# A change to a kernel

A Trainium2 kernel in raw Bass. Each change is traced through the code before it is run; then its result is given, and at the end why.

## The inputs

From the reference program:

~~~python
D_MODEL = 1024
BATCH = 1
SEQ = 256
DEPTH = 2
CHUNK = 64
Q_BLOCK = 128
N_MIXERS = 2
ATTN_HEADS = 8
ATTN_HEAD_DIM = D_MODEL // (2 * ATTN_HEADS)
ALIBI_MAX_BIAS = 8.0
MLSTM_INNER = 2 * D_MODEL
MLSTM_HEADS = 4
MLSTM_HEAD_DIM = MLSTM_INNER // MLSTM_HEADS
MLSTM_CONV = 4
QKV_BLOCK = 4
FFN_DENSE = ((8 * D_MODEL // 3 + 127) // 128) * 128
N_EXPERTS = 8
TOP_K = 2
FFN_EXPERT = 7 * D_MODEL // 2
N_ATTN_LAYERS = (DEPTH + 1) // 2
N_MLSTM_LAYERS = DEPTH // 2
NORM_EPS = 1e-6
kernel_name = 'hybrid_diffattn_mlstm_moe_trunk'
_drawn_inputs = setup_inputs
def setup_inputs(seed: int = 0) -> dict:
    key = jax.random.key(seed)
    ks = jax.random.split(key, 32)
    f32 = jnp.float32
    D, NA, NM = D_MODEL, N_ATTN_LAYERS, N_MLSTM_LAYERS
    DI, NH, DA = MLSTM_INNER, MLSTM_HEADS, ATTN_HEAD_DIM
    G = DI // QKV_BLOCK
    def nrm(k, shape, scale):
        return jax.random.normal(k, shape, f32) * scale
    b_gate = jnp.concatenate([nrm(ks[19], (NM, NH), 0.1),
                              jnp.linspace(3.0, 6.0, NH, dtype=f32)[None, :] + nrm(ks[20], (NM, NH), 0.1)], axis=-1)
    return {
        'x': nrm(ks[0], (BATCH, SEQ, D), 1.0),
        'c': nrm(ks[1], (BATCH, D), 1.0),
        'mod_w': nrm(ks[2], (DEPTH, D, 6 * D), D ** -0.5),
        'mod_b': nrm(ks[3], (DEPTH, 6 * D), 0.02),
        'norm_g': 1.0 + nrm(ks[4], (DEPTH, 4, D), 0.05),
        'attn_w_in': nrm(ks[5], (NA, D, 3 * D), D ** -0.5),
        'attn_w_out': nrm(ks[6], (NA, D, D), D ** -0.5),
        'attn_lambda': nrm(ks[7], (NA, 4, DA), 0.1),
        'attn_subln': 1.0 + nrm(ks[8], (NA, 2 * DA), 0.05),
        'ffn_w_gate': nrm(ks[9], (NA, D, FFN_DENSE), D ** -0.5),
        'ffn_w_up': nrm(ks[10], (NA, D, FFN_DENSE), D ** -0.5),
        'ffn_w_down': nrm(ks[11], (NA, FFN_DENSE, D), FFN_DENSE ** -0.5),
        'mlstm_w_in': nrm(ks[12], (NM, D, 2 * DI), D ** -0.5),
        'mlstm_conv_w': nrm(ks[13], (NM, MLSTM_CONV, DI), MLSTM_CONV ** -0.5),
        'mlstm_conv_b': nrm(ks[14], (NM, DI), 0.02),
        'mlstm_w_q': nrm(ks[15], (NM, G, QKV_BLOCK, QKV_BLOCK), QKV_BLOCK ** -0.5),
        'mlstm_w_k': nrm(ks[16], (NM, G, QKV_BLOCK, QKV_BLOCK), QKV_BLOCK ** -0.5),
        'mlstm_w_v': nrm(ks[17], (NM, G, QKV_BLOCK, QKV_BLOCK), QKV_BLOCK ** -0.5),
        'mlstm_w_gate': nrm(ks[18], (NM, 3 * DI, 2 * NH), (3 * DI) ** -0.5),
        'mlstm_b_gate': b_gate,
        'mlstm_skip': 1.0 + nrm(ks[21], (NM, DI), 0.05),
        'mlstm_norm': 1.0 + nrm(ks[22], (NM, DI), 0.05),
        'mlstm_w_out': nrm(ks[23], (NM, DI, D), DI ** -0.5),
        'moe_w_router': nrm(ks[24], (NM, D, N_EXPERTS), D ** -0.5),
        'moe_b_router': nrm(ks[25], (NM, N_EXPERTS), 0.01),
        'moe_w_gate': nrm(ks[26], (NM, N_EXPERTS, D, FFN_EXPERT), D ** -0.5),
        'moe_w_up': nrm(ks[27], (NM, N_EXPERTS, D, FFN_EXPERT), D ** -0.5),
        'moe_w_down': nrm(ks[28], (NM, N_EXPERTS, FFN_EXPERT, D), FFN_EXPERT ** -0.5),
    }
def setup_inputs(seed=0):
    import zlib
    import numpy as np
    out = dict(_drawn_inputs(seed))
    spreads = {}
    factors = {}
    for name, (base, spread) in spreads.items():
        noise = np.random.default_rng([zlib.crc32(name.encode()), seed]).standard_normal(out[name].shape)
        drawn = base * np.exp(spread * noise) if base else spread * noise
        out[name] = __import__('jax').numpy.asarray(drawn.astype(out[name].dtype))
    for name, factor in factors.items():
        out[name] = (out[name] * factor).astype(out[name].dtype)
    return out
~~~

## The kernel

This version passes the check below. Parts that the changes do not touch are left out, as marked.

~~~python
from collections import namedtuple
from contextlib import ExitStack
from functools import partial
import concourse.bass as bass
from concourse import mybir
ALU = mybir.AluOpType
ACT = mybir.ActivationFunctionType
F32 = mybir.dt.float32
I32 = mybir.dt.int32
U32 = mybir.dt.uint32
AX_X = mybir.AxisListType.X
P = 128
D = 1024
KT = D // P
S = 256
TT = S // P
# ... lines 17 to 24 left out
E = 8
FE = 7 * D // 2
# ... lines 27 to 35 left out
SLOTS = 7
SLOT = 4096
WC = 512
DK = SLOT // D
DOWN_CHUNKS = [2, 2, 2, 4, 4, 4, 4]
UB = 4
# ... lines 42 to 59 left out
PLAN = chunk_plan()
# ... lines 61 to 75 left out
EJ = FE // WC
FIRST = E - 1
RANKS = [0] + [(i + 1) // 2 if i % 2 else E - i // 2 for i in range(1, E)]
STEP = WC // P
WIDTHS = [P // 2] + list(range(P, S + 1, 16))
COARSE = [P // 2, P, P + P // 2, S]
HALF = P // 2
THIRD = RANKS.index(3)
GROUPS = [[RANKS.index(r) for r in places] for places in ([1, 3, 5, 7], [2, 4, 6])]
WIDE_WIDTHS = list(range(P, S + 1, 16))
# ... lines 86 to 107 stand in the diff
    for s in range(n + 2):
        if s < n:
            order += [(s, 0), (s, 1)]
        if s >= 2:
            order.append((s - 2, 2))
    return order
CAPS = [[min(S, (2 * S // RANKS[p] + 15) // 16 * 16) for p in places] for places in GROUPS]
ANY_BASE = [0, len(GROUPS[0])]
ANY_UNIT = [0, len(UNITS[0])]
# ... lines 117 to 124 left out
def trunk(nc, a, out):
    with ExitStack() as ctx:
        def sb(name, shape, dt=F32):
            return ctx.enter_context(nc.sbuf_tensor(name, shape, dt))
        def sem(name):
            return ctx.enter_context(nc.semaphore(name))
# ... lines 131 to 136 left out
        ident = sb("ident", [P, P])
# ... lines 138 to 141 left out
        slot_iota = sb("slot_iota", [P, S])
# ... lines 143 to 146 left out
        modc = sb("modc", [P, 2, 48])
        mul_c = sb("mul_c", [P, 4, KT])
# ... lines 149 to 194 left out
        arena = sb("arena", [P, 17712])
        at = [0]
        def area(n, first=None):
            if first is not None:
                at[0] = first
            at[0] += n
            assert at[0] <= 17712, at[0]
            return arena[:, at[0] - n:at[0]]
        xn = area(2048, 0).rearrange("p (t d) -> p t d", t=TT)
# ... lines 204 to 238 left out
        y_sum = area(TT * D).rearrange("p (t d) -> p t d", t=TT)
        logits_T = y_sum[:, 0, 0:S]
        scat_sel = area(2 * TT * S)
        scat = scat_sel[:, 0:TT * S].rearrange("p (t s) -> p t s", t=TT)
        sel = scat_sel[:, TT * S:2 * TT * S].rearrange("p (t s) -> p t s", t=TT)
        selw = area(TT * S).rearrange("p (t s) -> p t s", t=TT)
        pairs = area(2 * E * E).rearrange("p (b i e) -> p b i e", b=2, i=E)
# ... lines 246 to 255 stand in the diff
        yn = area(3 * WC).rearrange("p (i n) -> p i n", i=3)
        scat_w = area(TT * S).rearrange("p (t s) -> p t s", t=TT)
        scat_n = area(3 * S).rearrange("p (i s) -> p i s", i=3)
        assert at[0] <= 13312
        xa = area(KT * 624, 2048).rearrange("p (k s) -> p k s", k=KT)
        ya = area(KT * 624).rearrange("p (k s) -> p k s", k=KT)
        eha = [area(STEP * S).rearrange("p (k s) -> p k s", k=STEP), scat_sel.rearrange("p (k s) -> p k s", k=STEP)]
        assert at[0] <= 13312
        any_flat = xa.rearrange("p k s -> p (k s)")
        any_yw = any_flat[:, 0:TT * D].rearrange("p (t d) -> p t d", t=TT)
# ... lines 266 to 272 stand in the diff
        sel_g = scratch[:, 0:TT * 448].rearrange("p (t s) -> p t s", t=TT)
        ps = ctx.enter_context(nc.psum_tensor("ps", [P, 8, 512], F32))
        cA, cB, cC = 0, P, 2 * P
        conv_w = lambda j, t: vecs[:, cA + j * IT + t:cA + j * IT + t + 1]
        conv_b = lambda t: vecs[:, cA + 64 + t:cA + 65 + t]
        skip = lambda t: vecs[:, cA + 80 + t:cA + 81 + t]
# ... lines 279 to 353 left out
        spread = sem("spread")
# ... lines 355 to 357 left out
        group_sel = sem("group_sel")
        group_gathered = sem("group_gathered")
        group_x = sem("group_x")
        group_selw = sem("group_selw")
        group_turned = sem("group_turned")
        group_scat = sem("group_scat")
        filled = sem("filled")
        silued = sem("silued")
        mulled = sem("mulled")
        turned = sem("turned")
# ... lines 368 to 376 stand in the diff
        any_gathered = sem("any_gathered")
        any_x = sem("any_x")
        any_full = sem("any_full")
        any_silu = sem("any_silu")
        any_hidden = sem("any_hidden")
        any_down = sem("any_down")
        any_added = sem("any_added")
# ... lines 384 to 390 left out
        quarters_spread = sem("quarters_spread")
# ... lines 392 to 413 left out
        order = {(m, f): i for i, (m, f, n, r) in enumerate(PLAN)}
# ... lines 415 to 455 left out
        def sp_program(sp):
# ... lines 457 to 467 left out
            for i, (m, f, n, r) in enumerate(PLAN):
                if i >= SLOTS:
                    sp.wait_ge(*read_by[i - SLOTS])
                dst = slot_down(i % SLOTS, n) if m in ("attn_out", "down", "mlstm_out") else slot_up(i % SLOTS, n)
                sp.dma_start(dst, weights(m, f, n)).then_inc(landed[i % SLOTS], 16)
# ... lines 473 to 476 left out
            for g, places in enumerate(GROUPS):
                members = [sp.value_load(order_e[0:1, p:p + 1], min_val=0, max_val=E - 1) for p in places]
# ... lines 479 to 560 left out
        def act_program(act):
# ... lines 562 to 566 left out
            def squares_x(n, t):
# ... lines 568 to 571 left out
                act.activation(xn[:, t], x[:, t], ACT.Square, accum_out=sq_sum[:, t:t + 1]).then_inc(sq_ready, 1)
            def normed_x(t, powers):
                act.wait_ge(rstd_ready, powers)
                act.activation(xn[:, t], x[:, t], ACT.Copy, scale=rstd[:, t:t + 1]).then_inc(xn_ready, 1)
            def squares_y(n, t):
# ... lines 577 to 580 left out
                act.activation(xn[:, t], y_banks(t), ACT.Square, accum_out=sq_sum[:, t:t + 1]).then_inc(sq_ready, 1)
# ... lines 582 to 595 left out
            act.activation(cond[:, :, 31], c_cols, ACT.Silu).then_inc(cond_ready, 1)
# ... lines 597 to 604 left out
            act.activation(w_router[:, :, 0:E], ps[:, 5, 384:384 + E * KT].rearrange("p (n k) -> p k n", n=E), ACT.Copy).then_inc(tables_ready, 1)
# ... lines 606 to 616 left out
            def move_aT(h):
# ... lines 618 to 620 left out
                act.activation(aT[:, h % 2], ps[:, 4 + h % 2, 0:384], ACT.Copy).then_inc(aT_ready, 1)
# ... lines 622 to 638 left out
            for ft in range(FT):
                act.wait_ge(u_full, u + ft + 1)
                act.activation(hid[:, ft, :], ps[:, (u + ft) % UB, 0:S], ACT.Silu).then_inc(silu_ready, 1)
# ... lines 642 to 650 left out
            for h in range(MH):
# ... lines 652 to 657 left out
                act.activation(z_in(h), z_in(h), ACT.Silu).then_inc(silu_ready, 1)
# ... lines 659 to 663 left out
            act.nop().then_inc(silu_moe, 2)
            act.nop().then_inc(turn_free, 2)
            def expert(e, width):
                tiles, sw = shape_of(width)
                act.wait_ge(scat_full, e + 1)
                act.activation(scat[:, 0:tiles, :],
                               ps[:, 4, 0:tiles * S].rearrange("p (t s) -> p t s", t=tiles), ACT.Copy).then_inc(scat_ready, 1)
                if tiles == 1:
                    for j in range(EJ + 1):
                        if j < EJ:
# ... lines 674 to 676 left out
                            act.activation(hx[0:width, j % 2, 0:WC], ps[0:width, 2 * (j % 2)], ACT.Silu).then_inc(silu_moe, STEP)
                        if j:
                            m = j - 1
                            act.wait_ge(turn_full, step_count(e, m))
                            act.activation(eh[:, STEP * m:STEP * j, 0:width],
                                           ps[:, 6 + m % 2].rearrange("p (c s) -> p c s", c=STEP)[:, :, 0:width],
                                           ACT.Copy).then_inc(turn_free, STEP)
                else:
                    for ft in range(ET):
                        act.wait_ge(step_full, ft_count(e, ft))
                        act.activation(eh[:, ft, 0:width], ps[:, ft % UB, 0:width], ACT.Silu).then_inc(silu_moe, 1)
                    act.nop().then_inc(turn_free, ET)
# ... lines 689 to 694 left out
                ins.then_inc(ye_ready, 1)
            def group(g, slim):
                units = UNITS[g]
                n = len(units)
                columns = lambda u: S if slim and u.member >= SLIM_FROM[g] else WC
                def hidden(u):
# ... lines 701 to 710 stand in the diff
                            act.wait_ge(turned, u.turn - 1)
                        act.activation(hn[0:HALF, u.turn % 2, 0:columns(u)], ps[0:HALF, u.fill % UB, 0:columns(u)],
                                       ACT.Silu).then_inc(silued, 1)
                def turned_hidden(u):
                    act.wait_ge(turned, u.turn + 1)
                    earlier = [v for v in units if not v.wide and v.turn == u.turn - 2]
                    for v in earlier:
                        act.wait_ge(down_full, v.down + v.downs)
                    size = columns(u) // 2
                    act.activation(ehn[:, u.turn % 2].rearrange("p k s -> p (k s)")[:, 0:size], ps[:, 6 + u.turn % 2, 0:size],
                                   ACT.Copy).then_inc(copied, 1)
                for s in range(n + 1):
                    if s < n:
                        hidden(units[s])
                    if s == 0:
                        act.wait_ge(group_turned, g + 1)
                        act.activation(scat_w, ps[:, 4].rearrange("p (t s) -> p t s", t=TT), ACT.Copy)
                        narrow = len(GROUPS[g]) - 1
                        act.activation(scat_n[:, 0:2], ps[:, 5].rearrange("p (i s) -> p i s", i=2), ACT.Copy)\
                            .then_inc(group_scat, 1 if narrow > 2 else 2)
                        if narrow > 2:
# ... lines 732 to 740 stand in the diff
                    v = ANY_UNIT[g] + s
                    for ft in range(STEP):
                        act.wait_ge(any_full, STEP * v + ft + 1)
                        if ft == 0 and s >= 2:
                            act.wait_ge(any_down, STEP * (v - 1))
                        act.activation(eha[v % 2][:, ft], ps[:, ft, 0:S], ACT.Silu).then_inc(any_silu, 1)
                for i, cap in enumerate(CAPS[g]):
                    m = ANY_BASE[g] + i
                    tiles, sw = shape_of(cap)
                    act.wait_ge(any_turned, m + 1)
                    act.activation(any_scat[:, 0:tiles], ps[:, 4, 0:tiles * S].rearrange("p (t s) -> p t s", t=tiles),
                                   ACT.Copy).then_inc(any_scattered, 1)
# ... lines 753 to 763 left out
            for t in range(TT):
                act.wait_ge(moe_done, t + 1)
                act.activation(xn[:, t], y_sum[:, t], ACT.Square, accum_out=sq_sum[:, t:t + 1]).then_inc(sq_ready, 1)
# ... lines 767 to 779 left out
        def decide(eng, loaded, choice):
# ... lines 781 to 783 left out
            def compare(choice, label):
                place, options = choice
                later = []
# ... lines 787 to 808 left out
        def pe_program(pe):
            u = Count()
            reads = Count()
            def bank():
                n = u.next()
                if n > UB:
                    pe.wait_ge(u_free, n - UB)
# ... lines 816 to 850 left out
            def mod_turn(n):
                pe.wait_ge(mod_rows_ready, n)
                pe.transpose(ps[:, 6, 0:P], mod_rows, ident[:]).then_inc(mod_turned, 1)
            def transposes(src, ready, before):
                fills = [bank() for _ in range(KT // 2)]
# ... lines 856 to 870 left out
            def project(matrix, chunks, lhs, free, between=None):
                pe.wait_ge(t_free, free)
                last = chunks[-1][0] + chunks[-1][1] - 1
# ... lines 874 to 947 left out
            def turn(h):
# ... lines 949 to 995 left out
            first = 0
# ... lines 997 to 1135 left out
            def expert(e, width):
                tiles, sw = shape_of(width)
# ... lines 1138 to 1151 left out
                def step(j):
# ... lines 1153 to 1167 left out
                    ins.then_inc(step_full, STEP)
                def turn(j, chunks_read):
# ... lines 1170 to 1176 left out
                    ins.then_inc(turn_full, STEP)
                def hidden_tile(ft):
# ... lines 1179 to 1182 left out
                    if ft >= UB:
                        pe.wait_ge(hx_ready, ft_count(e, ft - UB))
                    for half in range(2):
                        w = slot_up((2 * j + half) % SLOTS)
                        dst = ps[:, ft % UB, half * S:half * S + width]
# ... lines 1188 to 1194 left out
                def down(j):
# ... lines 1196 to 1220 left out
                else:
                    for ft in range(ET):
                        hidden_tile(ft)
                    pe.nop().then_inc(turn_full, ET)
# ... lines 1225 to 1235 left out
                ins.then_inc(spread, 1)
            pe.nop().then_inc(step_full, 2)
            pe.nop().then_inc(turn_full, 2)
            pe.wait_ge(counts_ready, 1)
            def group(g, w, slim):
                units = UNITS[g]
# ... lines 1242 to 1248 stand in the diff
                    c = GROUP_CHUNK[g][(s, part)]
                    pe.wait_ge(landed[c % SLOTS], 16 * (PRE_USES + c // SLOTS + 1))
                    return slot_up(c % SLOTS) if part < 2 else slot_down(c % SLOTS)
                def free_owed(ins):
# ... lines 1253 to 1271 stand in the diff
                    if g:
                        pe.wait_ge(group_added, g)
                    else:
                        pe.wait_ge(y_added, 1)
                    for st in range(TT):
                        for t in range(TT):
                            ins = pe.transpose(ps[:, 4, st * S + t * P:st * S + (t + 1) * P],
                                               selw_w[:, t, st * P:(st + 1) * P], ident[:])
                            if st == t == 0:
                                free_owed(ins)
                    for i in range(narrow):
                        for t in range(TT):
                            ins = pe.transpose(ps[:, 5 + i // 2, (i % 2) * S + t * P:(i % 2) * S + (t + 1) * P],
                                               selw_n[:, t, i], ident[:])
                    ins.then_inc(group_turned, 1)
# ... lines 1287 to 1294 stand in the diff
                            for ft in range(STEP):
                                if half == 0 and u.fill + ft >= UB:
# ... lines 1297 to 1303 stand in the diff
                                if half:
                                    ins.then_inc(filled, 1)
                            owed[0] += 1
                        return
                    wg, wu = arrived(s, 0), arrived(s, 1)
                    first = HALF * (u.member - 1)
                    if u.fill >= UB:
                        pe.wait_ge(mulled, u.fill - UB + 1)
# ... lines 1312 to 1326 left out
                    ins.then_inc(filled, 1)
                    owed[0] += 2
                def turn(s):
                    u = units[s]
                    pe.wait_ge(mulled, u.fill + 1)
                    if u.turn >= 2:
                        pe.wait_ge(copied, u.turn - 1)
                    if s >= 2:
                        pe.wait_ge(added, units[s - 2].down + units[s - 2].downs)
# ... lines 1336 to 1342 left out
                def down(s):
                    u = units[s]
                    wd = arrived(s, 2)
                    if u.down:
                        pe.wait_ge(added, u.down)
                    if u.wide:
                        pe.wait_ge(mulled, u.fill + u.fills)
                        for b in down_banks(g, s):
                            if b >= 2:
                                pe.wait_ge(copied, units[s + 1].turn + (1 if b == down_banks(g, s)[-1] else 0))
                            for half in range(2):
# ... lines 1354 to 1360 stand in the diff
                    elif is_slim(u):
                        pe.wait_ge(copied, u.turn + 1)
                        for k in range(STEP):
                            first = k % 2 * HALF + k // 2 * QUARTER
                            for q in range(4):
                                ins = pe.matmul(ps[QUARTER * q:QUARTER * (q + 1), 4 + u.turn % 2, 0:S],
# ... lines 1367 to 1371 left out
                    else:
                        pe.wait_ge(copied, u.turn + 1)
                        for k in range(STEP):
                            for half in range(2):
                                ins = pe.matmul(ps[half * HALF:(half + 1) * HALF, 4 + u.turn % 2], ehn[:, u.turn % 2, k],
                                                wd[:, k, half * 512:(half + 1) * 512], start=(k == 0), stop=(k == STEP - 1))
                                if k == half == 0:
# ... lines 1379 to 1431 stand in the diff
                    if s == 0:
# ... lines 1433 to 1444 stand in the diff
                offset = [sum(CAPS[g][:i]) for i in range(len(CAPS[g]))]
                base = ANY_UNIT[g]
                owed = [0]
                def arrived(s, part):
                    c = GROUP_CHUNK[g][(s, part)]
                    pe.wait_ge(landed[c % SLOTS], 16 * (PRE_USES + c // SLOTS + 1))
                    return slot_up(c % SLOTS) if part < 2 else slot_down(c % SLOTS)
                def free_owed(ins):
                    if owed[0]:
                        ins.then_inc(freed, owed[0])
                        owed[0] = 0
                def gather(i):
                    m = ANY_BASE[g] + i
                    pe.wait_ge(any_sel, m + 1)
                    for k in range(KT):
                        if KT * m + k >= UB:
                            pe.wait_ge(any_x, KT * m + k - UB + 1)
                        for t in range(TT):
                            ins = pe.matmul(ps[:, k % UB, 0:CAPS[g][i]], xn[:, t, k * P:(k + 1) * P], sel_a[:, t, 0:CAPS[g][i]],
                                            start=(t == 0), stop=(t == TT - 1))
                        ins.then_inc(any_gathered, 1)
                def step(s):
                    i = units[s].member
                    w = CAPS[g][i]
                    weights_in = [arrived(s, 0), arrived(s, 1)]
                    if s == 0:
                        pe.wait_ge(any_x, KT * (ANY_BASE[g] + len(CAPS[g])))
                    for ft in range(STEP):
                        if s:
                            pe.wait_ge(any_hidden, STEP * (base + s - 1) + ft + 1)
# ... lines 1475 to 1482 left out
                def down(s):
                    w = CAPS[g][units[s].member]
                    wd = arrived(s, 2)
                    pe.wait_ge(any_hidden, STEP * (base + s + 1))
                    for b in range(UB):
                        if s:
                            pe.wait_ge(any_added, UB * (base + s - 1) + b + 1)
# ... lines 1490 to 1498 left out
                def spread_member(i):
                    m = ANY_BASE[g] + i
                    tiles, sw = shape_of(CAPS[g][i])
# ... lines 1502 to 1511 left out
                    for st in range(tiles):
                        for dt in range(KT):
                            first = offset[i] + st * P
# ... lines 1515 to 1541 left out
        def dve_program(dve):
# ... lines 1543 to 1569 left out
            def modulation(n, first, last):
# ... lines 1571 to 1576 left out
                dve.tensor_tensor(c(modc), turned, c(mod_b), ALU.add).then_inc(t_free, 1)
# ... lines 1578 to 1580 left out
            def variance(t):
                dve.wait_ge(sq_ready, sums.next())
                dve.tensor_scalar(var[:, t:t + 1], sq_sum[:, t:t + 1], 1.0 / D, EPS, ALU.mult, ALU.add).then_inc(var_ready, 1)
# ... lines 1584 to 1748 left out
            def conv_pair(p):
                tiles = range(2 * p, 2 * p + 2)
# ... lines 1751 to 1880 left out
            index, picks, weights_in = rt[:, :, 5], rt[:, :, 8:10], rt[:, :, 10:12]
# ... lines 1882 to 1945 left out
            dve.wait_ge(counts_ready, 1)
            def pick_group(g):
                for i, p in enumerate(GROUPS[g]):
                    which = dve.value_load(order_e[0:1, p:p + 1], min_val=0, max_val=E - 1)
                    ins = dve.tensor_copy(picked[:, g, i], per_e[:, bass.ds(which, 1), :].rearrange("p a n -> p (a n)"))
                ins.then_inc(group_picked, 1)
# ... lines 1952 to 1963 stand in the diff
                for t in range(TT):
                    for i in range(1, len(GROUPS[g])):
                        copies = 4 if slim and i >= SLIM_FROM[g] else 2
                        dve.tensor_scalar(selw_n[:, t, i - 1].rearrange("p (c s) -> p c s", c=copies),
                                          slot_iota[:, 0:P // copies].unsqueeze(1).broadcast_to([P, copies, P // copies]),
                                          picked[:, g, i, t:t + 1], picked[:, g, i, 4 + t:5 + t], ALU.is_equal, ALU.mult)
# ... lines 1970 to 1981 stand in the diff
                dve.wait_ge(sq_ready, sums.n + t + 1)
                dve.tensor_scalar(var[:, t:t + 1], sq_sum[:, t:t + 1], 1.0 / D, EPS, ALU.mult, ALU.add).then_inc(var_ready, 1)
            def group(g, slim):
# ... lines 1985 to 2008 stand in the diff
                    for i, b in enumerate(down_banks(g, s) if u.wide else [u.turn % 2]):
                        dve.wait_ge(down_full, u.down + i + 1)
                        y = ytw[:, b * 512:(b + 1) * 512] if u.wide else yn[:, u.member - 1, 0:columns(u)]
                        part = ps[:, 4 + b] if u.wide else ps[:, 4 + b, 0:columns(u)]
                        if u.round:
# ... lines 2014 to 2033 stand in the diff
                        r = slice(c * 512, (c + 1) * 512)
                        ins = dve.tensor_tensor(y_sum[:, t, r], y_sum[:, t, r], ps[:, 4 + 2 * t + c], ALU.add)
                    if g:
                        ins.then_inc(moe_done, 1)
                        gated_sum(t)
                if g == 0:
                    ins.then_inc(group_added, 1)
            def any_group(g):
                units = UNITS[g]
                n = len(units)
                offset = [sum(CAPS[g][:i]) for i in range(len(CAPS[g]))]
                base = ANY_UNIT[g]
                if g:
                    pick_group(g)
                for i, w in enumerate(CAPS[g]):
# ... lines 2049 to 2053 left out
                    for k in range(KT):
                        dve.wait_ge(any_gathered, KT * m + k + 1)
                        dve.tensor_scalar(xa[:, k, offset[i]:offset[i] + w], ps[:, k % UB, 0:w], mul_c[:, 3, k:k + 1],
                                          modc[:, 1, 24 + k:25 + k], ALU.mult, ALU.add).then_inc(any_x, 1)
                def sums(s):
                    u = units[s]
# ... lines 2060 to 2066 stand in the diff
                        part = ps[:, 4 + b].rearrange("p (h s) -> p h s", h=2)[:, :, 0:CAPS[g][i]]
                        if u.round:
                            dve.tensor_tensor(dst, dst, part, ALU.add).then_inc(any_added, 1)
                        else:
                            dve.tensor_copy(dst, part).then_inc(any_added, 1)
                for s in range(n + 2):
# ... lines 2073 to 2096 left out
                if g:
                    dve.wait_ge(any_summed, ANY_BASE[1] + len(CAPS[1]))
                    dve.nop().then_inc(moe_done, TT)
                    for t in range(TT):
                        gated_sum(t)
            def expert(e, width):
                tiles, sw = shape_of(width)
                if tiles == 2:
                    first_gathered(P, width - P)
                if tiles == 1:
                    for j in range(EJ):
                        dve.wait_ge(silu_moe, step_count(e, j))
                        dve.tensor_tensor(hx[0:width, j % 2, 0:WC], hx[0:width, j % 2, 0:WC],
                                          ps[second_half(width), 2 * (j % 2) + 1], ALU.mult).then_inc(hx_ready, STEP)
# ... lines 2111 to 2120 left out
                else:
                    dve.nop().then_inc(half_ready, 1)
                dve.wait_ge(spread, e + 1)
# ... lines 2124 to 2179 left out
~~~

## The check

Each version is built for the chip and then run in the instruction-level simulator with its race detector on. The run must end, and the outputs must be finite and agree with the reference within bounds. A version can fail by a data race, a semaphore race, a deadlock, NaN or inf, wrong values, a read of memory that it has not written, or a refusal by the build. The simulator fills memory that was never written with NaN and refuses most reads of bytes that still belong to an earlier tile.

## Change 1, to the kernel above

~~~diff
--- before.py
+++ after.py
@@ -86,22 +86,48 @@
 QUARTER = P // 4
 SLIM_FROM = [2, 1]
 SLIM_PLACES = [places[first] for places, first in zip(GROUPS, SLIM_FROM)]
-Unit = namedtuple("Unit", "member round wide fill fills turn down downs")
+WIDE_AFTER = [[1, 4, 6, 9, 11, 14, 16], [1, 3, 5, 6, 8, 10, 11]]
+BASE = HALF * 3
+Unit = namedtuple("Unit", "member round wide fill fills silu turn down downs")
+Extra = namedtuple("Extra", "kind at half fill")
 def plan_groups():
-    fill = turn = down = 0
-    plans = []
-    for places in GROUPS:
-        units = []
-        for r in range(EJ):
-            for i in [1, 0] + list(range(2, len(places))):
+    fill = silu = turn = down = 0
+    plans, extras = [], []
+    for g, places in enumerate(GROUPS):
+        narrow = [(i, r) for r in range(EJ) for i in range(1, len(places))]
+        order = []
+        for count, unit in enumerate(narrow):
+            order += [(0, r) for r, after in enumerate(WIDE_AFTER[g]) if after == count] + [unit]
+        wide_end = order.index((0, EJ - 1)) + 2
+        later = {wide_end + 1: [("turn", st, half) for st in range(TT) for half in range(2)]}
+        for t in range(TT):
+            later[wide_end + 2 + t] = [("spread", t, half) for half in range(2)]
+        if g == 0:
+            later[len(order)] = [("gather", k, 0) for k in range(KT // 2)]
+            later[len(order) + 1] = [("gather", k, 0) for k in range(KT // 2, KT)] + [("near", i, 0) for i in range(KT // 2)]
+        units, more = [], {}
+        for s in range(len(order) + 2):
+            if s < len(order):
+                i, r = order[s]
                 wide = i == 0
-                units.append(Unit(i, r, wide, fill, STEP if wide else 1, turn, down, STEP if wide else 1))
+                units.append(Unit(i, r, wide, fill, STEP if wide else 1, silu, turn, down, STEP if wide else 1))
                 fill += units[-1].fills
+                silu += units[-1].fills
                 down += units[-1].downs
                 turn += 0 if wide else 1
+            more[s] = []
+            for kind, at, half in later.get(s, []):
+                more[s].append(Extra(kind, at, half, fill))
+                fill += 1
         plans.append(units)
-    return plans
-UNITS = plan_groups()
+        extras.append(more)
+    return plans, extras
+UNITS, EXTRAS = plan_groups()
+def extra_fills(g, kind):
+    return [x.fill for s in sorted(EXTRAS[g]) for x in EXTRAS[g][s] if x.kind == kind]
+def round_ahead(g, s):
+    u = UNITS[g][s]
+    return [i for i, v in enumerate(UNITS[g]) if v.member == u.member and v.round == u.round - 1][0]
 def group_order(g):
     n = len(UNITS[g])
     order = []
@@ -246,10 +272,11 @@
         keys = area(E)
         ranks = area(E)
         placed = area(2 * E).rearrange("p (b e) -> p b e", b=2)
+        yw = sb("yw", [P, TT, D])
         bn6 = sb("bn6", [P, TT, 6])
         picked = sb("picked", [P, 2, 4, 6])
         xq = area(KT * 448, 2048).rearrange("p (k s) -> p k s", k=KT)
-        ehw = area(STEP * S).rearrange("p (k s) -> p k s", k=STEP)
+        ehw = [area(STEP * S).rearrange("p (k s) -> p k s", k=STEP), scat_sel.rearrange("p (k s) -> p k s", k=STEP)]
         hn = area(2 * WC).rearrange("p (b n) -> p b n", b=2)
         ehn = area(2 * STEP * HALF).rearrange("p (b k s) -> p b k s", b=2, k=STEP)
         ytw = area(KT * S)
@@ -266,7 +293,6 @@
         any_selw = any_flat[:, TT * D:TT * D + TT * S].rearrange("p (t s) -> p t s", t=TT)
         any_scat = any_flat[:, TT * D + TT * S:TT * D + 2 * TT * S].rearrange("p (t s) -> p t s", t=TT)
         sel_a = scratch[:, 0:TT * S].rearrange("p (t s) -> p t s", t=TT)
-        yw = arena[:, 2048 + KT * 448:2048 + KT * 448 + TT * D].rearrange("p (t d) -> p t d", t=TT)
         last_gated = [scratch, arena[:, 2048:2048 + D]]
         selw_w = ytw[:, 0:TT * S].rearrange("p (t s) -> p t s", t=TT)
         selw_n = ytw[:, TT * S:TT * S + TT * 3 * P].rearrange("p (t i s) -> p t i s", t=TT, i=3)
@@ -368,9 +394,6 @@
         copied = sem("copied")
         down_full = sem("down_full")
         added = sem("added")
-        y_turned = sem("y_turned")
-        yw_act = sem("yw_act")
-        yw_dve = sem("yw_dve")
         group_spread = sem("group_spread")
         group_added = sem("group_added")
         any_sel = sem("any_sel")
@@ -701,10 +724,10 @@
                     if u.wide:
                         for ft in range(STEP):
                             act.wait_ge(filled, u.fill + ft + 1)
-                            if ft == 0 and u.round:
-                                last = [v for v in units if v.wide][u.round - 1]
+                            if ft == 0 and u.round >= 2:
+                                last = [v for v in units if v.wide][u.round - 2]
                                 act.wait_ge(down_full, last.down + last.downs)
-                            act.activation(ehw[:, ft], ps[:, (u.fill + ft) % UB, 0:S], ACT.Silu).then_inc(silued, 1)
+                            act.activation(ehw[u.round % 2][:, ft], ps[:, (u.fill + ft) % UB, 0:S], ACT.Silu).then_inc(silued, 1)
                     else:
                         act.wait_ge(filled, u.fill + 1)
                         if u.turn >= 2:
@@ -732,9 +755,6 @@
                             act.activation(scat_n[:, 2], ps[:, 6, 0:S], ACT.Copy).then_inc(group_scat, 1)
                     if s and not units[s - 1].wide:
                         turned_hidden(units[s - 1])
-                for st in range(TT):
-                    act.wait_ge(y_turned, 4 * g + 2 * st + 1)
-                    act.activation(yw[:, st, 0:512], ps[:, 2 * st], ACT.Copy).then_inc(yw_act, 1)
             def any_group(g):
                 units = UNITS[g]
                 for s, u in enumerate(units):
@@ -1242,7 +1262,6 @@
                 n = len(units)
                 is_slim = lambda u: slim and u.member >= SLIM_FROM[g]
                 narrow = len(GROUPS[g]) - 1
-                base = HALF * narrow
                 tiles, sw = shape_of(w)
                 owed = [0]
                 def arrived(s, part):
@@ -1253,19 +1272,15 @@
                     if owed[0]:
                         ins.then_inc(freed, owed[0])
                         owed[0] = 0
-                def gather(of):
-                    pe.wait_ge(group_sel, of + 1)
-                    if of:
-                        pe.wait_ge(mulled, units[-1].fill + units[-1].fills)
-                    cols = HALF * (len(GROUPS[1]) - 1) + S if of else base + w
+                def gather():
+                    pe.wait_ge(group_sel, 1)
+                    cols = BASE + w
                     for k in range(KT):
                         if k >= UB:
-                            pe.wait_ge(group_x, KT * of + k - UB + 1)
+                            pe.wait_ge(group_x, k - UB + 1)
                         for t in range(TT):
                             ins = pe.matmul(ps[:, k % UB, 0:cols], xn[:, t, k * P:(k + 1) * P], sel_g[:, t, 0:cols],
                                             start=(t == 0), stop=(t == TT - 1))
-                            if k == t == 0:
-                                free_owed(ins)
                         ins.then_inc(group_gathered, 1)
                 def turn_selections():
                     pe.wait_ge(group_selw, g + 1)
@@ -1287,8 +1302,10 @@
                 def step(s):
                     u = units[s]
                     def gathered(k):
-                        if s == 0:
-                            pe.wait_ge(group_x, KT * g + max(k, u.fill % UB + UB) + 1)
+                        if s == 0 and g == 0:
+                            pe.wait_ge(group_x, max(k, u.fill % UB + UB) + 1)
+                        elif s == k == 0:
+                            pe.wait_ge(mulled, extra_fills(0, "near")[-1] + 1)
                     if u.wide:
                         for half in range(2):
                             weights_in = arrived(s, half)
@@ -1297,7 +1314,7 @@
                                     pe.wait_ge(mulled, u.fill + ft - UB + 1)
                                 dst = ps[:, (u.fill + ft) % UB, half * S:half * S + w]
                                 for k in range(KT):
-                                    ins = pe.matmul(dst, weights_in[:, k, ft * P:(ft + 1) * P], xq[:, k, base:base + w],
+                                    ins = pe.matmul(dst, weights_in[:, k, ft * P:(ft + 1) * P], xq[:, k, BASE:BASE + w],
                                                     start=(k == 0), stop=(k == KT - 1))
                                     if ft == k == 0:
                                         free_owed(ins)
@@ -1354,7 +1371,7 @@
                                 dt = 2 * b + half
                                 for k in range(STEP):
                                     ins = pe.matmul(ps[:, 4 + b, half * S:half * S + w], wd[:, k, dt * P:(dt + 1) * P],
-                                                    ehw[:, k, 0:w], start=(k == 0), stop=(k == STEP - 1))
+                                                    ehw[u.round % 2][:, k, 0:w], start=(k == 0), stop=(k == STEP - 1))
                                     if dt == k == 0:
                                         free_owed(ins)
                             ins.then_inc(down_full, 1)
@@ -1379,53 +1396,74 @@
                                     free_owed(ins)
                         ins.then_inc(down_full, 1)
                     owed[0] += 1
-                def turn_wide_output():
-                    pe.wait_ge(mulled, units[-1].fill + units[-1].fills)
-                    pe.wait_ge(group_x, KT * 2)
-                    last = [v for v in units if v.wide][-1]
-                    pe.wait_ge(added, last.down + last.downs)
-                    for st in range(tiles):
-                        for dt in range(KT):
-                            b = 2 * st + dt // 4
-                            ins = pe.transpose(ps[:, b, (dt % 4) * P:(dt % 4 + 1) * P],
-                                               ytw[:, dt * S + st * P:dt * S + (st + 1) * P], ident[:])
-                            if st == dt == 0:
+                def extra(x):
+                    b = ps[:, x.fill % UB]
+                    pe.wait_ge(mulled, x.fill - UB + 1)
+                    if x.kind == "turn":
+                        last = [v for v in units if v.wide][-1]
+                        pe.wait_ge(added, last.down + last.downs)
+                        for i in range(4):
+                            dt = 4 * x.half + i
+                            ins = pe.transpose(b[:, i * P:(i + 1) * P], ytw[:, dt * S + x.at * P:dt * S + (x.at + 1) * P], ident[:])
+                            if i == 0:
                                 free_owed(ins)
-                            if dt % 4 == 3:
-                                ins.then_inc(y_turned, 3 if tiles == 1 and dt == KT - 1 else 1)
-                def spread_outputs():
+                    elif x.kind == "spread":
+                        pe.wait_ge(mulled, extra_fills(g, "turn")[-1] + 1)
+                        for st in range(tiles):
+                            ins = pe.matmul(b, scat_w[:, st, x.at * P:(x.at + 1) * P], yw[:, st, x.half * 512:(x.half + 1) * 512],
+                                            start=(st == 0), stop=(st == tiles - 1))
+                            if st < tiles - 1:
+                                free_owed(ins)
+                    elif x.kind == "gather":
+                        pe.wait_ge(group_sel, 2)
+                        for t in range(TT):
+                            ins = pe.matmul(b[:, 0:S], xn[:, t, x.at * P:(x.at + 1) * P], sel_g[:, t, BASE:BASE + S],
+                                            start=(t == 0), stop=(t == TT - 1))
+                            if t == 0:
+                                free_owed(ins)
+                    else:
+                        for j in range(2):
+                            k = 2 * x.at + j
+                            for t in range(TT):
+                                ins = pe.matmul(b[:, j * S:j * S + 2 * HALF], xn[:, t, k * P:(k + 1) * P], sel_g[:, t, 0:2 * HALF],
+                                                start=(t == 0), stop=(t == TT - 1))
+                                if j == t == 0:
+                                    free_owed(ins)
+                    ins.then_inc(filled, 1)
+                def spread_narrow():
                     pe.wait_ge(added, units[-1].down + units[-1].downs)
                     first_slim = SLIM_FROM[g] - 1 if slim else narrow
-                    for i in range(first_slim):
-                        for t in range(TT):
+                    for t in range(TT):
+                        for i in range(first_slim):
                             for half in range(2):
                                 r = slice(half * HALF, (half + 1) * HALF)
                                 ins = pe.matmul(ps[:, 4 + 2 * t + half], scat_n[r, i, t * P:(t + 1) * P], yn[r, i],
-                                                start=(i == 0), stop=False)
+                                                start=(i == 0), stop=(i == narrow - 1))
+                                if t == i == half == 0:
+                                    free_owed(ins)
+                        if not slim:
+                            ins.then_inc(group_spread, 1)
                     if slim:
                         for phase in range(2):
                             if phase:
                                 ins.then_inc(quarters_spread, 1)
                                 pe.wait_ge(quarters_spread, g + 1)
-                            for i in range(first_slim, narrow):
-                                for t in range(TT):
+                            for t in range(TT):
+                                for i in range(first_slim, narrow):
                                     for half in range(2):
                                         q = 2 * half + phase
                                         r = slice(q * QUARTER, (q + 1) * QUARTER)
                                         ins = pe.matmul(ps[:, 4 + 2 * t + half, phase * S:(phase + 1) * S],
-                                                        scat_n[r, i, t * P:(t + 1) * P], yn[r, i, 0:S], start=(i == phase == 0), stop=False)
+                                                        scat_n[r, i, t * P:(t + 1) * P], yn[r, i, 0:S], start=(i == phase == 0),
+                                                        stop=(phase == 1 and i == narrow - 1))
+                                        if first_slim == phase == t == half == 0 and i == 0:
+                                            free_owed(ins)
+                                if phase:
+                                    ins.then_inc(group_spread, 1)
                     else:
-                        ins.then_inc(quarters_spread, 1)
-                    pe.wait_ge(yw_act, 2 * (g + 1))
-                    pe.wait_ge(yw_dve, 2 * (g + 1))
-                    for t in range(TT):
-                        for half in range(2):
-                            for st in range(tiles):
-                                ins = pe.matmul(ps[:, 4 + 2 * t + half], scat_w[:, st, t * P:(t + 1) * P],
-                                                yw[:, st, half * 512:(half + 1) * 512], start=False, stop=(st == tiles - 1))
-                        ins.then_inc(group_spread, 1)
+                        pe.nop().then_inc(quarters_spread, 1)
                 if g == 0:
-                    gather(0)
+                    gather()
                 for s in range(n + 2):
                     if s < n:
                         step(s)
@@ -1433,12 +1471,11 @@
                         turn_selections()
                     if 1 <= s <= n and not units[s - 1].wide:
                         turn(s - 1)
+                    for x in EXTRAS[g][s]:
+                        extra(x)
                     if s >= 2:
                         down(s - 2)
-                    if s == n and g == 0:
-                        gather(1)
-                turn_wide_output()
-                spread_outputs()
+                spread_narrow()
             def any_group(g):
                 units = UNITS[g]
                 n = len(units)
@@ -1952,12 +1989,11 @@
                 dve.wait_ge(group_picked, g + 1)
             def select_group(g):
                 pick_group(g)
-                base = HALF * (len(GROUPS[g]) - 1)
                 for t in range(TT):
                     for i in range(1, len(GROUPS[g])):
                         dve.tensor_scalar(sel_g[:, t, HALF * (i - 1):HALF * i], slot_iota[:, 0:HALF], picked[:, g, i, t:t + 1],
                                           picked[:, g, i, 2 + t:3 + t], ALU.is_equal, ALU.mult)
-                    ins = dve.tensor_scalar(sel_g[:, t, base:base + S], slot_iota[:], picked[:, g, 0, t:t + 1],
+                    ins = dve.tensor_scalar(sel_g[:, t, BASE:BASE + S], slot_iota[:], picked[:, g, 0, t:t + 1],
                                             picked[:, g, 0, 2 + t:3 + t], ALU.is_equal, ALU.mult)
                 ins.then_inc(group_sel, 1)
             def weigh_group(g, slim):
@@ -1970,12 +2006,13 @@
                     ins = dve.tensor_scalar(selw_w[:, t], slot_iota[:], picked[:, g, 0, t:t + 1],
                                             picked[:, g, 0, 4 + t:5 + t], ALU.is_equal, ALU.mult)
                 ins.then_inc(group_selw, 1)
-            def gathered(g):
-                cols = HALF * (len(GROUPS[g]) - 1) + S
+            def modulate(k, first, size, part):
+                return dve.tensor_scalar(xq[:, k, first:first + size], part, mul_c[:, 3, k:k + 1], modc[:, 1, 24 + k:25 + k],
+                                         ALU.mult, ALU.add)
+            def gathered():
                 for k in range(KT):
-                    dve.wait_ge(group_gathered, KT * g + k + 1)
-                    dve.tensor_scalar(xq[:, k, 0:cols], ps[:, k % UB, 0:cols], mul_c[:, 3, k:k + 1], modc[:, 1, 24 + k:25 + k],
-                                      ALU.mult, ALU.add).then_inc(group_x, 1)
+                    dve.wait_ge(group_gathered, k + 1)
+                    modulate(k, 0, BASE + S, ps[:, k % UB, 0:BASE + S]).then_inc(group_x, 1)
             def gated_sum(t):
                 dve.wait_ge(moe_done, t + 1)
                 dve.tensor_tensor(last_gated[t], y_sum[:, t], gate_bc, ALU.mult)
@@ -1985,24 +2022,23 @@
                 units = UNITS[g]
                 n = len(units)
                 columns = lambda u: S if slim and u.member >= SLIM_FROM[g] else WC
-                members = len(GROUPS[g])
                 if g == 0:
-                    gathered(0)
+                    gathered()
                 weigh_group(g, slim)
                 def products(u):
                     if u.wide:
                         for ft in range(STEP):
-                            dve.wait_ge(silued, u.fill + ft + 1)
-                            dve.tensor_tensor(ehw[:, ft], ehw[:, ft], ps[:, (u.fill + ft) % UB, S:2 * S], ALU.mult)\
-                                .then_inc(mulled, 1)
+                            dve.wait_ge(silued, u.silu + ft + 1)
+                            h = ehw[u.round % 2][:, ft]
+                            dve.tensor_tensor(h, h, ps[:, (u.fill + ft) % UB, S:2 * S], ALU.mult).then_inc(mulled, 1)
                     else:
-                        dve.wait_ge(silued, u.fill + 1)
+                        dve.wait_ge(silued, u.silu + 1)
                         h = hn[0:HALF, u.turn % 2, 0:columns(u)]
                         dve.tensor_tensor(h, h, ps[HALF:P, u.fill % UB, 0:columns(u)], ALU.mult).then_inc(mulled, 1)
                 def sums(s):
                     u = units[s]
                     if u.round:
-                        last = units[s - members]
+                        last = units[round_ahead(g, s)]
                         dve.wait_ge(added, last.down + last.downs)
                     elif u.wide:
                         dve.wait_ge(group_turned, g + 1)
@@ -2014,20 +2050,32 @@
                             dve.tensor_tensor(y, y, part, ALU.add).then_inc(added, 1)
                         else:
                             dve.tensor_copy(y, part).then_inc(added, 1)
+                def extra(x):
+                    b = ps[:, x.fill % UB]
+                    dve.wait_ge(filled, x.fill + 1)
+                    part = slice(x.half * 512, (x.half + 1) * 512)
+                    if x.kind == "turn":
+                        ins = dve.tensor_copy(yw[:, x.at, part], b)
+                    elif x.kind == "spread":
+                        ins = dve.tensor_tensor(y_sum[:, x.at, part], y_sum[:, x.at, part], b, ALU.add)
+                    elif x.kind == "gather":
+                        ins = modulate(x.at, BASE, S, b[:, 0:S])
+                    else:
+                        for j in range(2):
+                            ins = modulate(2 * x.at + j, 0, 2 * HALF, b[:, j * S:j * S + 2 * HALF])
+                    ins.then_inc(mulled, 1)
+                if g:
+                    dve.wait_ge(group_added, g)
                 for s in range(n + 2):
                     if s < n:
                         products(units[s])
+                    for x in EXTRAS[g][s]:
+                        extra(x)
                     if s >= 2:
                         sums(s - 2)
                     if s == 4 and g == 0:
                         select_group(1)
-                    if s == n and g == 0:
-                        gathered(1)
-                for st in range(TT):
-                    dve.wait_ge(y_turned, 4 * g + 2 * st + 2)
-                    dve.tensor_copy(yw[:, st, 512:1024], ps[:, 2 * st + 1]).then_inc(yw_dve, 1)
-                if g:
-                    dve.wait_ge(group_added, g)
+                dve.wait_ge(mulled, extra_fills(g, "spread")[-1] + 1)
                 for t in range(TT):
                     dve.wait_ge(group_spread, TT * g + t + 1)
                     for c in range(2):
@@ -2060,7 +2108,7 @@
                     i = u.member
                     y = ya[:, :, offset[i]:offset[i] + CAPS[g][i]]
                     if u.round:
-                        dve.wait_ge(any_added, UB * (base + s - len(CAPS[g]) + 1))
+                        dve.wait_ge(any_added, UB * (base + round_ahead(g, s) + 1))
                     for b in range(UB):
                         dve.wait_ge(any_down, UB * (base + s) + b + 1)
                         dst = y[:, 2 * b:2 * b + 2]
~~~

### Trace

1. Hunks in order.
- Constants: `WIDE_AFTER`, `BASE = 192`; `Unit` gains `silu`; `Extra`, `EXTRAS` and `round_ahead` are new; unit order changes.
- SBUF: `yw` becomes its own [P, 2, 1024] tensor; `ehw` becomes a pair, the second on `scat_sel`.
- Semaphores `y_turned`, `yw_act`, `yw_dve` go.
- ACT: `ehw[round % 2]`, wait on round - 2; the `yw` copy goes.
- PE: `gather()` serves group 0 only; `extra(x)` does turn, spread, gather and near in banks 0-3; `spread_narrow` replaces the rest.
- DVE: `modulate`, `u.silu`, `round_ahead`, `extra`, and an earlier `group_added` wait. `any_group` uses `round_ahead`.

2. Plan numbers. RANKS = [0,1,7,2,6,3,5,4], so the groups have 4 and 3 members and EJ = 7. Group 0 has 21 narrow units plus 7 wide = 28. Wide indices are after + r: 1,5,8,12,15,19,22. `wide_end` = 24, turns at s=25, spreads at 26 and 27, gathers at 28 and 29, nears at 29. Group 1 has 21 units, wide at 1,4,7,9,12,15,17; turns at 20, spreads at 21 and 22. The loops run to n+1 = 29 and 22, so every extra is issued.

3. Do `filled` and `mulled` follow fill order? PE in iteration s does step(s), turn(s-1), extras, down(s-2); DVE does products(s), extras, sums(s-2). The planner numbers unit s and then its extras. Both counts match. `silued` has no extras, hence `silu`; group 1 starts it at 21 + 28 = 49 and fill at 49 + 16 = 65 (4 turn, 4 spread, 8 gather/near: 4+4+8+4 = 20 in fact, see next step).

4. Correction: group 0 extras are 4 turns, 4 spreads, 8 gathers, 4 nears = 20, so group 1 begins at fill 69. DVE waits on `u.silu`, PE and ACT on `u.fill`, each against its own counter. This agrees with the increments.

5. Can a fill bank be overwritten early? `extra` waits `mulled >= x.fill - 3`, the release of the same bank. Group 0's opening: unit 0 waits `group_x` up to 8 over k, so banks 1-3 are free for the wide unit's fills 1-3. Group 1's unit 0 waits for the last near (`mulled` 69). Closed.

6. Deadlock at the turns? At s=25 PE waits `added` for wide unit 22. Its down is issued at iteration 24, and DVE's sums(22) is at iteration 24, before DVE's extras of 25. Down(22) needs `copied` of unit 23, which ACT's turned_hidden(23) gives at s=24. In group 1 unit 17 goes down at 19, turns at 20. The spread waits for the last turn's `mulled`, which DVE gives one iteration earlier. No cycle.

7. Banks 6 and 7 with wide units only two apart (group 1: 7 and 9). Down(7) runs at iteration 9 after turn(8), waiting on `copied`. Turn(10) at iteration 11 waits `added` of unit 8, which covers unit 7. Down(9) waits `added >= u.down`, all earlier sums. The last wide in each group still has a narrow unit after it. `down_banks` is not printed; its use asks only that s+1 be narrow, which holds.

8. `ehw` pair. Round r waits `down_full` of round r-2, the last reader of the same half. In group 1 rounds 0 and 1 have no such wait, but `filled` comes from later PE matmuls than group 0's downs, and the Trainium skill's TensorE page has matmuls completing in program order. `scat_sel` has 2·2·256 = 1024 columns = STEP·S; expert readers of `scat` and `sel` are PE instructions before the first fill of round 1. Closed.

9. `xq` rewritten at 28 and 29. Gather writes columns 192-447, whose reader is the wide step, last at s=22. Near writes 0-127, last read by step(26). DVE first waits `filled` of later PE work. All eight k are covered: near i=0..3 gives k = 2i, 2i+1. Selection: `select_group(1)` writes 0-127 and 192-447 at s=4 and PE waits `group_sel` 2. The unused columns 128-191 are not read by group 1, members 1 and 2 only.

10. `yw` and `y_sum`. DVE writes `yw`, PE reads after `mulled`. When tiles is 1, `turn` still transposes st=1: DVE copies and adds whole 512-column banks into `ytw`, so its bytes are written, and that half of `yw` is unread by the spread. `y_sum` adds at 26 and 27 come after `filled`, whose PE instructions follow `y_added`; the final adds wait for the last spread's `mulled`; group 1 first waits `group_added` 1, already raised by group 0's last add.

11. `ytw` holds `selw_w` and `selw_n` for group 1. DVE rewrites it only after it consumed every turn. `scat_w` is rewritten after `group_turned` 2, later on PE than the spreads. `scat_w` before its first spread: ACT's copy precedes its `copied` increments, on which PE has waited.

12. `spread_narrow`. Non-slim: each bank 4+2t+half gets start at i=0 and stop at i=narrow-1, with one row half. Slim group 1: start in phase 0 clears the whole bank's bits; phase 1 writes columns 256-511 without start and overwrites. A bank receives one row tile per phase, with `quarters_spread` between phases. Columns 0-255 get no stop; the PSUM page says `last_mm` has no observable effect. `freed`: one `free_owed` sits on the first matmul in every case, and the tiles = 1 spread leaves its owed count to down. At most three chunks stay owed against seven slots.

13. `any_group`: `round_ahead` names the same member's earlier unit, so `any_added >= UB*(base + that + 1)` is already due in order. `spread_member`'s waits are in left-out lines.

14. Space: `yw` adds 8192 bytes per partition. The arena is 70848 bytes and seven fp32 slots 114688, together 185536. The other tensors are mostly left out, so no total can be formed; it remains a real exposure.

15. Weighing: no printed line yields a race, stall or wrong index. The riskiest new access is the early `y_sum` add by the spread extras, closed by `dve.wait_ge(mulled, extra_fills(g, "spread")[-1] + 1)` and by the `group_added` wait. The forecast is a pass, with space and the missing stop as residual doubts.

Verdict before the run: it passes the check (chance of passing: 75 in 100).

### Result

The version passed the check. It also gave the right result on a Trainium2 chip.

## Why change 1 passed

A near version failed with a semaphore race:

~~~text
SemaphoreRace: PE (I-40663) waits for semaphore $188 mulled >= 47, which can be met by DVE (I-79070) (incremented it to 47) and also by DVE (I-79072) (incremented it to 48): on hardware the wait may pass after either.
~~~

From that version to this one (the hunks that bear on the fault; 5 others are left out):

~~~diff
--- before.py
+++ after.py
@@ -742,11 +743,5 @@
                     act.activation(ehn[:, u.turn % 2].rearrange("p k s -> p (k s)")[:, 0:size], ps[:, 6 + u.turn % 2, 0:size],
                                    ACT.Copy).then_inc(copied, 1)
-                def extra(x):
-                    if x.kind == "turn":
-                        act.wait_ge(filled, x.fill + 1)
-                        act.activation(yw[:, x.at, x.half * 512:(x.half + 1) * 512], ps[:, x.fill % UB], ACT.Copy).then_inc(silued, 1)
-                    else:
-                        act.nop().then_inc(silued, 1)
-                for s in range(n + 2):
+                for s in range(n + 1):
                     if s < n:
                         hidden(units[s])
@@ -2060,17 +2053,15 @@
                 def extra(x):
                     b = ps[:, x.fill % UB]
+                    dve.wait_ge(filled, x.fill + 1)
+                    part = slice(x.half * 512, (x.half + 1) * 512)
                     if x.kind == "turn":
-                        dve.wait_ge(silued, x.fill + 1)
-                        ins = dve.nop()
+                        ins = dve.tensor_copy(yw[:, x.at, part], b)
+                    elif x.kind == "spread":
+                        ins = dve.tensor_tensor(y_sum[:, x.at, part], y_sum[:, x.at, part], b, ALU.add)
+                    elif x.kind == "gather":
+                        ins = modulate(x.at, BASE, S, b[:, 0:S])
                     else:
-                        dve.wait_ge(filled, x.fill + 1)
-                        if x.kind == "spread":
-                            y = y_sum[:, x.at, x.half * 512:(x.half + 1) * 512]
-                            ins = dve.tensor_tensor(y, y, b, ALU.add)
-                        elif x.kind == "gather":
-                            ins = modulate(x.at, BASE, S, b[:, 0:S])
-                        else:
-                            for j in range(2):
-                                ins = modulate(2 * x.at + j, 0, 2 * HALF, b[:, j * S:j * S + 2 * HALF])
+                        for j in range(2):
+                            ins = modulate(2 * x.at + j, 0, 2 * HALF, b[:, j * S:j * S + 2 * HALF])
                     ins.then_inc(mulled, 1)
                 if g:
~~~

The place most easily broken is the shared counter `mulled`. Its increments must arrive in fill order, because PE takes a value such as 47 as proof that the earlier product is complete. Group 0 has fills 0 to 46 through unit 25, then turns 47 to 50.

In the near version DVE's turn extra was `dve.wait_ge(silued, x.fill + 1)` and `ins = dve.nop()`, which then raised `mulled`. The first turn (fill 47) itself waits on PE for `mulled >= 44` and for `added` of unit 22, and `turn(24)` ahead of it waits for `mulled >= 46`. None of these waits covers the product of fill 46, so ACT's copy of the turn could finish while that product was still running. The nop could then increment before that product.

The message fits: 47 is likely that product, 48 likely the first turn's nop. The waiting PE instruction is likely the extra of fill 50 (50 - 4 + 1 = 47) or `turn(25)`, which also waits for 47. The message reports a wait that either increment can meet: the nop's is ordered neither after the wait nor after the product's increment, which the wait counts. The Trainium skill's PSUM page gives the mechanism: a sequencer nop does not wait for earlier engine work to complete.

Here `ins = dve.tensor_copy(yw[:, x.at, part], b)` does the move on DVE, whose queue that page calls strict FIFO. Every `mulled` increment now sits on a DVE compute instruction, and the simulator accepts them in fill order.

The trace in hindsight. Steps 3 to 5 carried the forecast: fill order, and the bank release at `x.fill - 3`. They matched counts but did not ask whether each `mulled` increment rode on an engine instruction or on a nop, which was the real danger.

Step 3 is false at "49 + 16 = 65" and "8 gather/near". There are 8 gathers and 4 nears, with 4 turns and 4 spreads, so 20 extras and a start at 69; step 4 corrects this.

Steps 7, 8 and 13 leaned on left-out lines: `down_banks`, the expert readers of `scat`, and the waits of `spread_member`. The pass settles the space doubt of step 14 for the build, and the missing stop of step 12 for the check; the chip's right result supports both.

To carry over. When new work joins an existing counted semaphore, check that every increment which a wait does not count is ordered after that wait or after the increments it counts. A nop's increment may overtake a product still in flight.
